# A change to a kernel

A Trainium2 kernel in Tile for eight cores. Each change is traced through the code before it is run; then its result is given, and at the end why.

## The inputs

From the reference program:

~~~python
D_MODEL = 2048
BATCH = 1
SEQ = 1024
DEPTH = 1
D_MIX = D_MODEL
POOL_WIDTH = D_MIX // 2
SSM_WIDTH = D_MIX - POOL_WIDTH
POOL_WINDOWS = (2, 4, 8, 16)
N_POOL_GROUPS = len(POOL_WINDOWS)
POOL_GROUP = POOL_WIDTH // N_POOL_GROUPS
SSM_GROUP = 16
N_SSM_GROUPS = SSM_WIDTH // SSM_GROUP
SSM_STATE = 64
PLE_DIM = 256
EPS = 1e-6
DT_MIN = 1e-3
DT_MAX = 1e-1
A_RE_MAX = -1e-4
kernel_name = "hybrid_pool_s5_parallel_heads"
_drawn_inputs = setup_float32
def setup_float32(seed: int = 0) -> dict:
    key = jax.random.key(0)
    ks = jax.random.split(key, 20)
    f32 = jnp.float32
    n = lambda k, shape, s: jax.random.normal(k, shape, f32) * s
    x = jax.random.normal(ks[0], (BATCH, SEQ, D_MODEL), f32)
    p = jax.random.normal(ks[1], (DEPTH, BATCH, SEQ, PLE_DIM), f32)
    norm_gain = 1.0 + n(ks[2], (DEPTH, D_MODEL), 0.02)
    w_in = n(ks[3], (DEPTH, D_MODEL, 2 * D_MIX), D_MODEL ** -0.5)
    w_pool = n(ks[4], (DEPTH, N_POOL_GROUPS, POOL_GROUP, POOL_GROUP), POOL_GROUP ** -0.5)
    pool_scale = 1.0 + n(ks[5], (DEPTH, POOL_WIDTH), 0.02)
    a_re = -0.5 + n(ks[6], (DEPTH, N_SSM_GROUPS, SSM_STATE), 0.01)
    a_im = (math.pi * jnp.arange(SSM_STATE, dtype=f32))[None, None, :] + n(
        ks[7], (DEPTH, N_SSM_GROUPS, SSM_STATE), 0.01)
    log_dt = jax.random.uniform(ks[8], (DEPTH, N_SSM_GROUPS), f32,
                                math.log(DT_MIN), math.log(DT_MAX))
    b_scale = (2.0 * SSM_GROUP) ** -0.5
    b_re = n(ks[9], (DEPTH, N_SSM_GROUPS, SSM_STATE, SSM_GROUP), b_scale)
    b_im = n(ks[10], (DEPTH, N_SSM_GROUPS, SSM_STATE, SSM_GROUP), b_scale)
    c_scale = SSM_STATE ** -0.5
    c_re = n(ks[11], (DEPTH, N_SSM_GROUPS, SSM_GROUP, SSM_STATE), c_scale)
    c_im = n(ks[12], (DEPTH, N_SSM_GROUPS, SSM_GROUP, SSM_STATE), c_scale)
    d_skip = n(ks[13], (DEPTH, SSM_WIDTH), 1.0)
    w_glu = n(ks[14], (DEPTH, SSM_WIDTH, 2 * SSM_WIDTH), SSM_WIDTH ** -0.5)
    w_out = n(ks[15], (DEPTH, D_MIX, D_MODEL), D_MIX ** -0.5)
    w_ple = n(ks[16], (DEPTH, PLE_DIM, D_MODEL), PLE_DIM ** -0.5)
    w_ple_gate = n(ks[17], (DEPTH, D_MODEL, D_MODEL), D_MODEL ** -0.5)
    final_gain = 1.0 + n(ks[18], (D_MODEL,), 0.02)
    return {"x": x, "p": p, "norm_gain": norm_gain, "w_in": w_in, "w_pool": w_pool,
            "pool_scale": pool_scale, "a_re": a_re, "a_im": a_im, "log_dt": log_dt,
            "b_re": b_re, "b_im": b_im, "c_re": c_re, "c_im": c_im, "d_skip": d_skip,
            "w_glu": w_glu, "w_out": w_out, "w_ple": w_ple, "w_ple_gate": w_ple_gate,
            "final_gain": final_gain}
def setup_float32(seed=0):
    import zlib
    import numpy as np
    out = dict(_drawn_inputs(seed))
    spreads = {}
    factors = {'norm_gain': 5.666,
     'pool_scale': 22.026,
     'a_re': 64.0,
     'a_im': 41.92,
     'log_dt': 42.184,
     'b_re': 58.896,
     'b_im': 58.88,
     'c_re': 59.28,
     'c_im': 58.264,
     'final_gain': 8.054,
     'p': 7.946,
     'w_ple': 7.938,
     'w_ple_gate': 8.0}
    for name, (base, spread) in spreads.items():
        noise = np.random.default_rng([zlib.crc32(name.encode()), seed]).standard_normal(out[name].shape)
        drawn = base * np.exp(spread * noise) if base else spread * noise
        out[name] = __import__('jax').numpy.asarray(drawn.astype(out[name].dtype))
    for name, factor in factors.items():
        out[name] = (out[name] * factor).astype(out[name].dtype)
    return out
def setup_inputs():
    return {k: jnp.asarray(v).astype(jnp.bfloat16) for k, v in setup_float32(0).items()}
~~~

## The kernel

This version passes the check below.

~~~python
import math
import numpy as np
from concourse import mybir, bass
from concourse.masks import make_identity
from concourse.libnrt import CoreAddress, get_dma_mask_from_physical, logical_to_physical_core_id
BF = mybir.dt.bfloat16
F32 = mybir.dt.float32
ACT = mybir.ActivationFunctionType
OP = mybir.AluOpType
RG = [list(range(8))]
ALL8 = ("core_a", "core_b", "hbm")
P = 128
MAGIC = 12582912.0
TWO_PI = 2.0 * math.pi
def input_shard_spec():
    return {
        "x": (None, ALL8, None),
        "p": (None, None, ALL8, None),
        "w_pool": (None, ("core_a", "core_b"), None, "hbm"),
        "pool_scale": (None, ALL8),
        "a_re": (None, ALL8, None),
        "a_im": (None, ALL8, None),
        "log_dt": (None, ALL8),
        "b_re": (None, ALL8, None, None),
        "b_im": (None, ALL8, None, None),
        "c_re": (None, ALL8, None, None),
        "c_im": (None, ALL8, None, None),
        "d_skip": (None, ALL8),
        "w_out": (None, None, ALL8),
        "w_ple": (None, None, ALL8),
        "w_ple_gate": (None, None, ALL8),
        "final_gain": (ALL8,),
    }
KEEP = {"w_ssm", "w_pf", "w_sg", "w_pg", "w_gl", "w_o", "w_pe", "w_g", "E1", "E2", "WV", "WS", "TB", "cosR", "sinR", "dec",
        "fg", "tab", "psc_raw", "ident", "mhalf", "F1", "Rk", "dk", "id16", "w_p2", "wpl", "wpT"}
def _core_table():
    t = np.zeros((8, 32), np.float32)
    for r in range(8):
        w = 2 << (r // 2)
        t[r, 0] = 1.0 / w
        for i in range(16):
            t[r, 1 + i] = w / min(i + 1, w)
    return t
def _split(v):
    c1 = np.float32(np.frombuffer(np.uint32(np.float32(v).view(np.uint32) & 0xFFFF0000).tobytes(), np.float32)[0])
    r = v - float(c1)
    c2 = np.float32(np.frombuffer(np.uint32(np.float32(r).view(np.uint32) & 0xFFFF0000).tobytes(), np.float32)[0])
    c3 = np.float32(r - float(c2))
    return float(c1), float(c2), float(c3)
def kernel(tc, ins, outs):
    nc = tc.nc
    out = outs[0]
    V, S, G, T, D = nc.vector, nc.scalar, nc.gpsimd, nc.tensor, nc.sync
    from contextlib import ExitStack
    with ExitStack() as es, ExitStack() as es2:
        pool = es.enter_context(tc.tile_pool(name="sb", bufs=1))
        ps = es.enter_context(tc.tile_pool(name="ps", bufs=1, space=bass.MemoryType.PSUM))
        cur = [pool]
        def sb(shape, dt, name, **kw):
            return (cur[0] if name not in KEEP else pool).tile(shape, dt, name=name, **kw)
        def acc(name):
            return ps.tile([P, 1024], F32, name=name, tag="acc", bufs=2)
        def sm(name, shape=None, dt=F32):
            return ps.tile(shape or [P, 512], dt, name=name, tag="sm", bufs=4)
        hn = [sb([P, 8, 512], BF, f"hn{q}") for q in range(4)]
        pT = sb([P, 2, 8, 128], BF, "pT")
        xc = sb([P, 8, 256], BF, "xc")
        gall = [sb([P, 8, 8, 128], BF, "gall")]
        yaall = [sb([P, 8, 512], BF, f"yaall{h}") for h in range(2)]
        yball = [sb([P, 8, 512], BF, f"yball{h}") for h in range(2)]
        hall = hn
        fin = [yaall[0], yball[0], yaall[1], yball[1]]
        fsm = [sb([P, 8, 2], F32, f"fsm{q}") for q in range(4)]
        shared = [*hn, pT, xc, *gall, *yaall, *yball, *fsm]
        early = ExitStack()
        cur[0] = early.enter_context(tc.tile_pool(name="early", bufs=1))
        es2.enter_context(tc.manual_schedule())
        SYNC = mybir.DependencyInfo(mybir.DependencyClass.Sync, mybir.DependencyReason.DATA)
        x_sb = sb([P, 2048], BF, "x_sb")
        for i in range(2):
            D.dma_start(out=x_sb[:, i * 1024:(i + 1) * 1024], in_=ins["x"][0, :, i * 1024:(i + 1) * 1024])
        one = sb([P, 1], F32, "one")
        V.memset(one[:], 1.0)
        dummy = sb([P, 1], F32, "dummy")
        S.activation(dummy[:], one[:], ACT.Exp)
        pidS = D.partition_id()
        w_in = ins["w_in"]
        def wslice(pid, blk, n, g=False, lo=0, nk=16):
            off = (pid >> 1) * 256 if g else pid * 128 + blk * 1024
            return w_in[0, lo * P:(lo + nk) * P, bass.ds(off, n)].rearrange("(k p) c -> p k c", p=P)
        ldt = sb([P, 8], BF, "ldt")
        S.dma_start(out=ldt[:], in_=ins["log_dt"][0, :].partition_broadcast(P))
        a_raw = sb([8, 2, 2, 64], BF, "a_raw")
        for i, nm in enumerate(("a_re", "a_im")):
            S.dma_start(out=a_raw[:, i, :, :], in_=ins[nm][0, :, :].unsqueeze(1).to_broadcast([8, 2, 64]))
        gn_raw = sb([16, 128], BF, "gn_raw")
        S.dma_start(out=gn_raw[:], in_=ins["norm_gain"][0, :].rearrange("(k p) -> k p", p=P))
        ident = sb([P, P], BF, "ident")
        make_identity(nc, ident[:])
        mhalf = sb([P, 1], F32, "mhalf")
        G.memset(mhalf[:], -0.5)
        c_raw = sb([P, 2, 2, 64], BF, "c_raw")
        b_raw = sb([P, 2, 8, 16], BF, "b_raw")
        for i, nm in enumerate(("c_re", "c_im")):
            G.dma_start(out=c_raw[:, i, :, :], in_=ins[nm][0, :, :, :].rearrange("g c n -> (g c) n").unsqueeze(1).to_broadcast([P, 2, 64]))
        for i, nm in enumerate(("b_re", "b_im")):
            for h in range(2):
                G.dma_start(out=b_raw[h * 64:(h + 1) * 64, i, :, :], in_=ins[nm][0, :, :, :].rearrange("g n c -> n g c"))
        w_ssm = sb([P, 16, 128], BF, "w_ssm", tag="wB")
        D.dma_start(out=w_ssm[:], in_=wslice(pidS, 2, 128))
        w_sg = sb([P, 16, 128], BF, "w_sg")
        D.dma_start(out=w_sg[:, 0:8], in_=wslice(pidS, 3, 128, lo=0, nk=8))
        dsk = sb([16, 8], BF, "dsk")
        D.dma_start(out=dsk[:], in_=ins["d_skip"][0, :].rearrange("(g c) -> c g", c=16))
        id16 = sb([16, 16], F32, "id16")
        TB = sb([P, 8, 128], BF, "TB")
        with tc.collective(replica_groups=RG, shared_outs=[t[:] for t in shared], sems=21) as cc:
            sems = list(cc.sems)
            def bcast(dst, src, sem, pat="R p f -> S p R f", a2a=False, wait=True, **kw):
                k = {"rearrange": pat} if a2a else {"repeat": pat}
                return cc.remote_dma_broadcast_einops(dst, src, remote_sem=sem, **k, **kw)
            ss = sb([P, 2], F32, "ss")
            junk = sb([P, 1024], BF, "junk", tag="ta")
            junk2 = sb([P, 1024], BF, "junk2", tag="tb")
            dt = sb([P, 8], F32, "dt")
            S.activation(dt[:], ldt[:], ACT.Exp)
            S.activation(junk[:], x_sb[:, 0:1024], ACT.Square, accum_out=ss[:, 0:1])
            aps = sm("aps", [P, 2, 8], BF)
            for i in range(2):
                T.transpose(aps[:, i, :], a_raw[:, i, :, :].rearrange("g h n -> g (h n)"), ident[:8, :8])
            lam_re = sb([P, 8], F32, "lam_re")
            lam_im = sb([P, 8], F32, "lam_im")
            V.tensor_scalar(lam_re[:], aps[:, 0, :], -1e-4, None, OP.min)
            V.tensor_copy(lam_im[:], aps[:, 1, :])
            Ad = sb([P, 8], F32, "Ad")
            ang = sb([P, 8], F32, "ang")
            V.tensor_mul(Ad[:], lam_re[:], dt[:])
            V.tensor_mul(ang[:], lam_im[:], dt[:])
            V.scalar_tensor_tensor(junk2[:], x_sb[:, 1024:2048], 1.0, x_sb[:, 1024:2048], OP.mult, OP.mult, accum_out=ss[:, 1:2])
            ms = sb([P, 1], F32, "ms")
            V.tensor_scalar(ms[:], ss[:, 0:1], ss[:, 1:2], None, OP.add)
            V.tensor_scalar(ms[:], ms[:], 1.0 / 2048, 1e-6, OP.mult, OP.add)
            rstd = sb([P, 1], F32, "rstd")
            G.tensor_tensor(rstd[:], ms[:], mhalf[:], OP.pow)
            tau = sb([P, 4, 8, 9], F32, "tau")
            G.iota(tau[:], [[0, 4], [0, 8], [1, 9]], base=0, channel_multiplier=0, allow_small_or_imprecise_dtypes=True)
            kio = sb([P, 8, 128], F32, "kio", tag="tc")
            G.iota(kio[:], [[0, 8], [1, 128]], base=0, channel_multiplier=0, allow_small_or_imprecise_dtypes=True)
            nrd = sb([P, 8], F32, "nrd")
            red = sb([P, 8], F32, "red")
            frac = sb([P, 8], F32, "frac")
            f8 = sb([P, 8], F32, "f8")
            n8 = sb([P, 8], F32, "n8")
            c1, c2, c3 = _split(TWO_PI)
            V.tensor_scalar(nrd[:], ang[:], 1.0 / TWO_PI, MAGIC, OP.mult, OP.add)
            V.tensor_scalar(nrd[:], nrd[:], MAGIC, None, OP.subtract)
            V.scalar_tensor_tensor(red[:], nrd[:], -c1, ang[:], OP.mult, OP.add)
            xn = sb([P, 2048], BF, "xn")
            gain = sb([P, 16], F32, "gain")
            gps = sm("gps", [P, 16], BF)
            T.transpose(gps[:], gn_raw[:], ident[:16, :16])
            xt = []
            for q in range(4):
                V.tensor_scalar(xn[:, q * 512:(q + 1) * 512], x_sb[:, q * 512:(q + 1) * 512], rstd[:, 0:1], None, OP.mult)
                if q == 0:
                    V.tensor_copy(gain[:], gps[:])
                tp = sm(f"xt{q}", [P, 4, 128], BF)
                for i in range(4):
                    kt = q * 4 + i
                    T.transpose(tp[:, i, :], xn[:, kt * 128:(kt + 1) * 128], ident[:])
                xt.append(tp)
            ht = [sb([P, 512], BF, f"ht{q}") for q in range(4)]
            def evac(q):
                if q % 2 == 0:
                    return V.tensor_mul(ht[q][:].rearrange("p (i t) -> p i t", i=4), xt[q][:], gain[:, q * 4:q * 4 + 4].unsqueeze(2).to_broadcast([P, 4, 128]))
                for i in range(4):
                    r = S.activation(ht[q][:, i * 128:(i + 1) * 128], xt[q][:, i, :], ACT.Copy, scale=gain[:, q * 4 + i:q * 4 + i + 1])
                return r
            def send(q):
                inc = bcast(hn[q][:], ht[q][:], sems[q])
                cc.wait_inc(sems[q], inc, acquire=[hn[q][:]])
            evac(0)
            ev1 = evac(1)
            V.scalar_tensor_tensor(red[:], nrd[:], -c2, red[:], OP.mult, OP.add)
            V.scalar_tensor_tensor(red[:], nrd[:], -c3, red[:], OP.mult, OP.add)
            V.tensor_scalar(frac[:], red[:], 1.0 / TWO_PI, None, OP.mult)
            send(0)
            mg_in = sb([P, 8, 9], F32, "mg_in")
            V.tensor_mul(mg_in[:], tau[:, 0, :, :], Ad[:].unsqueeze(2).to_broadcast([P, 8, 9]))
            V.tensor_scalar(f8[:], frac[:], 8.0, None, OP.mult)
            V.tensor_scalar(n8[:], f8[:], MAGIC, MAGIC, OP.add, OP.subtract)
            V.tensor_sub(f8[:], f8[:], n8[:])
            mag = sb([P, 8, 9], F32, "mag")
            S.activation(mag[:], mg_in[:], ACT.Exp)
            S.activation(dummy[:], mag[:, 0, 0:1], ACT.Silu)
            send(1)
            evac(2)
            send(2)
            ev3 = evac(3)
            G.tensor_mul(kio[:], kio[:], f8[:].unsqueeze(2).to_broadcast([P, 8, 128]))
            send(3)
            inc = bcast(xc[:], x_sb[:], sems[5], "R p (S c) -> S p R c", a2a=True)
            cc.wait_inc(sems[5], inc, acquire=[xc[:]])
            kr = sb([P, 8, 128], F32, "kr", tag="td")
            G.tensor_scalar(kr[:], kio[:], MAGIC, MAGIC, OP.add, OP.subtract)
            G.tensor_sub(kio[:], kio[:], kr[:])
            cps = sm("cps", [P, 2, 128], BF)
            for i in range(2):
                T.transpose(cps[:, i, :], c_raw[:, i].rearrange("p h n -> p (h n)"), ident[:])
            cT = sb([P, 2, 8, 16], F32, "cT")
            ld = D.dma_start(out=w_sg[:, 8:16], in_=wslice(pidS, 3, 128, lo=8, nk=8))
            tc.add_manual_dep(ld.ins, ev3.ins.name, SYNC)
            w_p2 = sb([P, 16, 256], BF, "w_p2", tag="wA")
            ld = D.dma_start(out=w_p2[:], in_=wslice(pidS, 0, 256, True))
            tc.add_manual_dep(ld.ins, ev3.ins.name, SYNC)
            wpl = sb([P, 2, 128], BF, "wpl")
            D.dma_start(out=wpl[:], in_=ins["w_pool"][0, 0, :, :].rearrange("(k p) c -> p k c", p=P))
            p_sb = sb([P, 256], BF, "p_sb")
            D.dma_start(out=p_sb[:], in_=ins["p"][0, 0, :, :])
            psc_raw = sb([P, 1], BF, "psc_raw")
            D.dma_start(out=psc_raw[:], in_=ins["pool_scale"][0, :].rearrange("(p o) -> p o", o=1))
            fg = sb([P, 256], BF, "fg")
            D.dma_start(out=fg[:], in_=ins["final_gain"][:].partition_broadcast(P))
            w_pg = sb([P, 16, 128], BF, "w_pg")
            D.dma_start(out=w_pg[:], in_=wslice(pidS, 1, 128))
            def proj(dst, w, q):
                for h in range(2):
                    for i in range(4):
                        kt = q * 4 + i
                        T.matmul(dst[:, h * 512:(h + 1) * 512], lhsT=w[:, kt, :],
                                 rhs=hn[q][:, 4 * h:4 * h + 4, i * 128:(i + 1) * 128],
                                 start=(kt == 0), stop=(kt == 15))
            a_s = acc("a_s")
            a_g = acc("a_g")
            ph = sb([P, 4], F32, "ph")
            for i, (lo, hi) in enumerate(((0.25, 0.5), (0.5, 0.75), (0.25, 0.0), (0.5, 0.25))):
                V.memset(ph[0:64, i:i + 1], lo)
                V.memset(ph[64:128, i:i + 1], hi)
            th1 = sb([P, 2, 8], F32, "th1")
            th2 = sb([P, 2, 8], F32, "th2")
            V.tensor_scalar(th1[:, 0], frac[:], 0.25, None, OP.add)
            V.tensor_copy(th1[:, 1], frac[:])
            V.tensor_scalar(th2[:], th1[:], MAGIC, MAGIC, OP.add, OP.subtract)
            V.tensor_sub(th1[:], th1[:], th2[:])
            sc = sb([P, 2, 8], F32, "sc")
            S.activation(sc[:], th1[:], ACT.Sin, scale=6.283185)
            tt = sb([P, 4, 8, 9], F32, "tt")
            t2 = sb([P, 4, 8, 9], F32, "t2")
            V.tensor_mul(tt[:], tau[:], frac[:].unsqueeze(1).unsqueeze(3).to_broadcast([P, 4, 8, 9]))
            V.tensor_add(tt[:], tt[:], ph[:].unsqueeze(2).unsqueeze(3).to_broadcast([P, 4, 8, 9]))
            V.tensor_scalar(t2[:], tt[:], MAGIC, MAGIC, OP.add, OP.subtract)
            V.tensor_sub(tt[:], tt[:], t2[:])
            cs4 = sb([P, 4, 8, 9], F32, "cs4")
            S.activation(cs4[:], tt[:], ACT.Sin, scale=6.283185)
            nre = sb([P, 8], F32, "nre")
            nim = sb([P, 8], F32, "nim")
            den = sb([P, 8], F32, "den")
            tq = sb([P, 8], F32, "tq")
            tr = sb([P, 8], F32, "tr")
            qre = sb([P, 8], F32, "qre")
            qim = sb([P, 8], F32, "qim")
            V.tensor_mul(den[:], lam_re[:], lam_re[:])
            V.tensor_mul(tq[:], lam_im[:], lam_im[:])
            V.tensor_mul(nre[:], sc[:, 0], mag[:, :, 1])
            V.tensor_mul(nim[:], sc[:, 1], mag[:, :, 1])
            V.tensor_add(den[:], den[:], tq[:])
            V.tensor_scalar(nre[:], nre[:], 1.0, None, OP.subtract)
            V.reciprocal(den[:], den[:])
            V.tensor_mul(qre[:], nre[:], lam_re[:])
            V.tensor_mul(tq[:], nim[:], lam_im[:])
            V.tensor_mul(qim[:], nim[:], lam_re[:])
            V.tensor_mul(tr[:], nre[:], lam_im[:])
            V.tensor_add(qre[:], qre[:], tq[:])
            V.tensor_sub(qim[:], qim[:], tr[:])
            V.tensor_mul(qre[:], qre[:], den[:])
            V.tensor_mul(qim[:], qim[:], den[:])
            V.tensor_mul(cs4[:], cs4[:], mag[:].unsqueeze(1).to_broadcast([P, 4, 8, 9]))
            Y1 = sb([P, 8, 8], F32, "Y1")
            Y2 = sb([P, 8, 8], F32, "Y2")
            ty = sb([P, 8, 8], F32, "ty")
            tz = sb([P, 8, 8], F32, "tz")
            qreb = qre[:].unsqueeze(2).to_broadcast([P, 8, 8])
            qimb = qim[:].unsqueeze(2).to_broadcast([P, 8, 8])
            V.tensor_mul(Y1[:], cs4[:, 2, :, 0:8], qreb)
            V.tensor_mul(ty[:], cs4[:, 3, :, 0:8], qimb)
            V.tensor_mul(Y2[:], cs4[:, 3, :, 0:8], qreb)
            V.tensor_mul(tz[:], cs4[:, 2, :, 0:8], qimb)
            V.tensor_add(Y1[:], Y1[:], ty[:])
            V.tensor_sub(Y2[:], Y2[:], tz[:])
            F1 = sb([P, 8, 8, 16], BF, "F1")
            f1a = sb([P, 8, 8, 16], F32, "f1a", tag="ta")
            f1b = sb([P, 8, 8, 16], F32, "f1b", tag="tb")
            for j in range(8):
                V.tensor_mul(f1a[:, :, j, :], b_raw[:, 0], Y1[:, :, 7 - j:8 - j].to_broadcast([P, 8, 16]))
                (V if j < 3 else G).tensor_mul(f1b[:, :, j, :], b_raw[:, 1], Y2[:, :, 7 - j:8 - j].to_broadcast([P, 8, 16]))
            V.tensor_copy(cT[:].rearrange("p i g c -> p i (g c)"), cps[:])
            V.tensor_add(F1[:], f1a[:], f1b[:])
            S.activation(one[:], one[:], ACT.Copy)
            sinR = sb([P, 1024], BF, "sinR")
            cosR = sb([P, 1024], BF, "cosR")
            S.activation(sinR[:], kio[:].rearrange("p g k -> p (g k)"), ACT.Sin, scale=6.283185)
            hpi = sb([P, 1], F32, "hpi")
            V.memset(hpi[:], math.pi / 2)
            S.activation(kr[:], kio[:], ACT.Abs)
            S.activation(cosR[:], kr[:].rearrange("p g k -> p (g k)"), ACT.Sin, scale=-6.283185, bias=hpi[:])
            dec = sb([P, 8, 128], F32, "dec")
            V.tensor_copy(dec[:], mag[:, :, 8:9].to_broadcast([P, 8, 128]))
            V.memset(dec[:, :, 0:1], 0.0)
            warm = sm("warm")
            for i in range(7):
                T.matmul(warm[:], lhsT=ident[:], rhs=xn[:, 0:512], start=True, stop=True)
            proj(a_s, w_ssm, 0)
            proj(a_g, w_sg, 0)
            proj(a_s, w_ssm, 1)
            proj(a_s, w_ssm, 2)
            proj(a_s, w_ssm, 3)
            proj(a_g, w_sg, 1)
            WV = sb([P, 8, 128], BF, "WV")
            WS = sb([P, 8, 128], BF, "WS")
            wvp = sm("wvp", [P, 8, 128], BF)
            for g in range(8):
                T.transpose(wvp[:, g, :], F1[:, g].rearrange("p j c -> p (j c)"), ident[:])
            S.activation(WV[:], wvp[:], ACT.Copy)
            S.activation(WS[:, :, 0:64], wvp[:, :, 64:128], ACT.Copy)
            S.activation(WS[:, :, 64:128], wvp[:, :, 0:64], ACT.Copy, scale=-1.0)
            E1 = sb([P, 8, 9, 16], BF, "E1")
            E2 = sb([P, 8, 9, 16], BF, "E2")
            e1 = sb([P, 8, 9, 16], F32, "e1", tag="ta")
            e2 = sb([P, 8, 9, 16], F32, "e2", tag="tb")
            cre = cT[:, 0].unsqueeze(2).to_broadcast([P, 8, 9, 16])
            cim = cT[:, 1].unsqueeze(2).to_broadcast([P, 8, 9, 16])
            X1 = cs4[:, 0].unsqueeze(3).to_broadcast([P, 8, 9, 16])
            X2 = cs4[:, 1].unsqueeze(3).to_broadcast([P, 8, 9, 16])
            V.tensor_mul(e1[:], cre, X1)
            G.tensor_mul(e2[:], cim, X2)
            e3 = sb([P, 8, 9, 16], F32, "e3", tag="te")
            e4 = sb([P, 8, 9, 16], F32, "e4", tag="tf")
            G.tensor_mul(e4[:], cim, X1)
            V.tensor_add(E1[:], e1[:], e2[:])
            V.tensor_mul(e3[:], cre, X2)
            make_identity(nc, id16[:])
            dkf = sb([16, 8], F32, "dkf")
            dk = sb([16, 8, 16], F32, "dk")
            G.tensor_copy(dkf[:], dsk[:])
            G.tensor_mul(dk[:], id16[:].unsqueeze(1).to_broadcast([16, 8, 16]), dkf[:].unsqueeze(2).to_broadcast([16, 8, 16]))
            V.tensor_sub(E2[:], e3[:], e4[:])
            G.memset(TB[:], 0.0)
            pp = sm("pp", [P, 2, 128], BF)
            for i in range(2):
                T.transpose(pp[:, i, :], p_sb[:, i * 128:(i + 1) * 128], ident[:])
            pt_s = sb([P, 256], BF, "pt_s")
            S.copy(pt_s[:], pp[:].rearrange("p a b -> p (a b)"))
            inc = bcast(pT[:], pt_s[:].rearrange("p (a t) -> p a t", a=2), sems[4], "R p a t -> S p a R t")
            cc.wait_inc(sems[4], inc, acquire=[pT[:]])
            pidG = G.partition_id()
            tab_d = nc.inline_tensor(_core_table(), name="core_tab")
            tab = sb([P, 32], F32, "tab")
            G.dma_start(out=tab[:], in_=tab_d[bass.ds(pidG, 1), :].squeeze(0).partition_broadcast(P))
            early.close()
            cur[0] = es2.enter_context(tc.tile_pool(name="late", bufs=1, reuse_waits="tile"))
            us = sb([P, 1024], BF, "us", tag="zb")
            S.copy(us[:, 0:512], a_s[:, 0:512])
            V.tensor_copy(us[:, 512:1024], a_s[:, 512:1024])
            proj(a_g, w_sg, 2)
            tk = sm("tk", [P, 8, 128], BF)
            ut = sb([P, 8, 8, 16], BF, "ut", tag="zc")
            for j in range(8):
                T.transpose(tk[:, j, :], us[:, bass.ds(j, 128, 8)], ident[:])
            V.tensor_copy(ut[:].rearrange("p g j c -> p j g c"), tk[:].rearrange("p j (g c) -> p j g c", g=8))
            xT = [sb([P, 1024], BF, f"xT{ct}") for ct in range(2)]
            for ct in range(2):
                xp = sm("xp", [P, 8, 128], BF)
                for R in range(8):
                    T.transpose(xp[:, R, :], xc[:, R, ct * 128:(ct + 1) * 128], ident[:])
                S.copy(xT[ct][:].rearrange("p (j k) -> p k j", j=8), xp[:].rearrange("p r (k j) -> p (r k) j", j=8))
            up = sm("up", [P, 8, 128], BF)
            for g in range(8):
                T.transpose(up[:, g, :], ut[:, g].rearrange("p j c -> p (j c)"), ident[:])
            U = sb([P, 8, 128], BF, "U")
            V.tensor_copy(U[:], up[:])
            zb = sb([P, 1024], BF, "zb", tag="zb")
            zc = sb([P, 8, 128], BF, "zc", tag="zc")
            zs = sb([P, 8, 128], BF, "zs")
            m1 = sb([P, 1024], F32, "m1", tag="m1")
            m2 = sb([P, 1040], F32, "m2", tag="m2")
            for h in range(2):
                vp = sm("vp")
                vs = sm("vs")
                for g4 in range(4):
                    g = h * 4 + g4
                    T.matmul(vp[:, g4 * 128:(g4 + 1) * 128], lhsT=WV[:, g, :], rhs=U[:, g, :], start=True, stop=True)
                    T.matmul(vs[:, g4 * 128:(g4 + 1) * 128], lhsT=WS[:, g, :], rhs=U[:, g, :], start=True, stop=True)
                sl = slice(h * 512, (h + 1) * 512)
                V.tensor_mul(m1[:, sl], vp[:], cosR[:, sl])
                V.tensor_mul(m2[:, sl], vs[:], sinR[:, sl])
                V.tensor_add(m1[:, sl], m1[:, sl], m2[:, sl])
                V.tensor_tensor_scan(zb[:, sl], dec[:, 4 * h:4 * h + 4, :].rearrange("p g k -> p (g k)"), m1[:, sl], 0.0, OP.mult, OP.add)
                V.tensor_mul(zc[:, 4 * h:4 * h + 4].rearrange("p g k -> p (g k)"), zb[:, sl], cosR[:, sl])
                (G if h == 0 else V).tensor_mul(zs[:, 4 * h:4 * h + 4].rearrange("p g k -> p (g k)"), zb[:, sl], sinR[:, sl])
            wpT = sb([P, 2, 2048], BF, "wpT", tag="wC")
            for kq in range(4):
                fp = sm("fp", [P, 2, 512], BF)
                for i in range(4):
                    for c in range(2):
                        kt = kq * 4 + i
                        T.transpose(fp[:, c, i * 128:(i + 1) * 128], w_p2[:, kt, c * 128:(c + 1) * 128], ident[:])
                S.copy(wpT[:, :, kq * 512:(kq + 1) * 512], fp[:])
            proj(a_g, w_sg, 3)
            Rk = sb([16, 8, 128], BF, "Rk")
            for hf in range(2):
                kp = sm("kp", [16, 4, 128])
                for g4 in range(4):
                    g = hf * 4 + g4
                    T.matmul(kp[:, g4, :], lhsT=F1[:, g, 7, :], rhs=E1[:, g, 0:8, :].rearrange("p t c -> p (t c)"), start=True, stop=True)
                gs = slice(hf * 4, hf * 4 + 4)
                V.tensor_add(Rk[:, gs, 0:16], kp[:, :, 0:16], dk[:, gs, :])
                S.copy(Rk[:, gs, 16:128], kp[:, :, 16:128])
            for j in range(8):
                D.dma_start(out=TB[j * 16:(j + 1) * 16, :, j * 16:128], in_=Rk[:, :, 0:(8 - j) * 16])
            sgs = sb([P, 1024], BF, "sgs")
            for h in range(2):
                S.activation(sgs[:].rearrange("p (j k) -> p k j", j=8)[:, 64 * h:64 * h + 64, :],
                             a_g[:, h * 512:(h + 1) * 512].rearrange("p (k j) -> p k j", j=8), ACT.Silu)
            cs = sb([P, 16 + 1024], F32, "cs", tag="m2")
            ones = sb([P, 1024], BF, "ones")
            G.memset(ones[:], 1.0)
            G.memset(cs[:, 0:16], 0.0)
            w_pf = sb([P, 16, 128], BF, "w_pf")
            for kq in range(4):
                fp2 = sm("fp2", [P, 4, 128])
                for i in range(4):
                    kt = kq * 4 + i
                    for c in range(2):
                        T.matmul(fp2[:, i, :], lhsT=wpT[:, c, kt * 128:(kt + 1) * 128], rhs=wpl[:, c, :], start=(c == 0), stop=(c == 1))
                S.copy(w_pf[:, kq * 4:(kq + 1) * 4, :], fp2[:])
            w_gl = sb([P, 8, 2, 128], BF, "w_gl", tag="wB")
            for i in range(2):
                D.dma_start(out=w_gl[:, :, i, :], in_=ins["w_glu"][0, :, bass.ds(pidS * 128 + i * 1024, 128)].rearrange("(k p) c -> p k c", p=P))
            w_pe = sb([P, 2, 256], BF, "w_pe")
            D.dma_start(out=w_pe[:], in_=ins["w_ple"][0, :, :].rearrange("(k p) c -> p k c", p=P))
            w_o = sb([P, 16, 256], BF, "w_o", tag="wC")
            D.dma_start(out=w_o[:], in_=ins["w_out"][0, :, :].rearrange("(k p) c -> p k c", p=P))
            w_g = sb([P, 16, 256], BF, "w_g", tag="wA")
            D.dma_start(out=w_g[:], in_=ins["w_ple_gate"][0, :, :].rearrange("(k p) c -> p k c", p=P))
            a_p = acc("a_p")
            for q in range(4):
                proj(a_p, w_pf, q)
            tot = []
            def ssm_out(h):
                yp = sm("yp")
                for g4 in range(4):
                    g = h * 4 + g4
                    b0 = g4 * 128
                    T.matmul(yp[:, b0:b0 + 128], lhsT=TB[:, g, :], rhs=U[:, g, :], start=True, stop=False)
                    T.matmul(yp[:, b0 + 1:b0 + 128], lhsT=E1[:, g, 1:9, :].rearrange("p t c -> p (t c)"), rhs=zc[:, g, 0:127], start=False, stop=False)
                    T.matmul(yp[:, b0 + 1:b0 + 128], lhsT=E2[:, g, 1:9, :].rearrange("p t c -> p (t c)"), rhs=zs[:, g, 0:127], start=False, stop=True)
                for g4 in range(4):
                    g = h * 4 + g4
                    gl = sb([P, 128], BF, f"gl{g}")
                    S.activation(gl[:], yp[:, g4 * 128:g4 * 128 + 128], ACT.Gelu_apprx_tanh)
                    tot.append(bcast(gall[0][g * 16:(g + 1) * 16], gl[:].rearrange_multi_partition("(j c) k -> j c k", c=16), sems[6], "R j c k -> S c j R k"))
            ssm_out(0)
            ssm_out(1)
            cc.wait_inc(sems[6], sum(tot), acquire=[t[:] for t in gall])
            psc = sb([P, 1], F32, "psc")
            V.tensor_copy(psc[:], psc_raw[:])
            V.tensor_tensor_scan(cs[:, 16:], ones[:], a_p[:], 0.0, OP.mult, OP.add)
            pidV = V.partition_id()
            win = sb([P, 1024], F32, "win", tag="m1")
            V.tensor_sub(win[:], cs[:, 16:], cs[:, bass.ds(nc.s_assert_within(16 - (1 << ((pidV >> 1) + 1)), 0, 14), 1024)])
            V.tensor_mul(win[:, 0:16], win[:, 0:16], tab[:, 1:17])
            V.scalar_tensor_tensor(win[:], win[:], tab[:, 0:1], a_p[:], OP.mult, OP.subtract)
            a_q = acc("a_q")
            for q in range(4):
                proj(a_q, w_pg, q)
            pgs = sb([P, 1024], BF, "pgs")
            for h in range(2):
                S.activation(pgs[:, h * 512:(h + 1) * 512], a_q[:, h * 512:(h + 1) * 512], ACT.Silu)
            ya = sb([P, 1024], BF, "ya")
            V.scalar_tensor_tensor(ya[:].rearrange("p (j k) -> p k j", j=8), win[:].rearrange("p (k j) -> p k j", j=8), psc[:, 0:1],
                                   pgs[:].rearrange("p (k j) -> p k j", j=8), OP.mult, OP.mult)
            inc = sum(bcast(yaall[h][:], ya[:, h * 512:(h + 1) * 512], sems[7]) for h in range(2))
            cc.wait_inc(sems[7], inc, acquire=[t[:] for t in yaall])
            ple = sb([P, 8, 256], BF, "ple")
            for b in range(0, 8, 2):
                pp_ = sm("plep", [P, 2, 256])
                for i in range(2):
                    for k2 in range(2):
                        T.matmul(pp_[:, i, :], lhsT=pT[:, k2].rearrange("p r t -> p (r t)")[:, bass.ds(b + i, 128, 8)], rhs=w_pe[:, k2, :], start=(k2 == 0), stop=(k2 == 1))
                S.activation(ple[:, b:b + 2, :], pp_[:], ACT.Copy, scale=0.5)
            th = sb([P, 1024], F32, "th", tag="m1")
            tg = sb([P, 1040], F32, "tg", tag="m2")
            for h in range(2):
                ag = acc(f"ag{h}")
                for ct in (1, 0):
                    for R in range(8):
                        T.matmul(ag[:, ct * 512:ct * 512 + 512], lhsT=w_gl[:, R, ct, :], rhs=gall[0][:, 4 * h:4 * h + 4, R, :],
                                 start=(R == 0), stop=(R == 7))
                sl = slice(h * 512, (h + 1) * 512)
                S.activation(th[:, sl], ag[:, 512:1024], ACT.Tanh, scale=0.5)
                V.scalar_tensor_tensor(tg[:, sl], th[:, sl], 1.0, ag[:, 0:512], OP.add, OP.mult)
                yb = sb([P, 512], BF, f"yb{h}")
                V.scalar_tensor_tensor(yb[:], tg[:, sl], 0.5, sgs[:, sl], OP.mult, OP.mult)
                inc = bcast(yball[h][:], yb[:], sems[8 + h])
                cc.wait_inc(sems[8 + h], inc, acquire=[yball[h][:]])
            hnat = sb([P, 8, 256], BF, "hnat")
            for h in range(2):
                hT = sb([P, 2, 512], BF, f"hT{h}")
                for ct in range(2):
                    o_ = sm(f"ao{h}{ct}")[:]
                    for R in range(8):
                        T.matmul(o_, lhsT=w_o[:, R, ct * 128:(ct + 1) * 128], rhs=yaall[h][:, R, :], start=(R == 0), stop=False)
                    for R in range(8):
                        T.matmul(o_, lhsT=w_o[:, 8 + R, ct * 128:(ct + 1) * 128], rhs=yball[h][:, R, :], start=False, stop=(R == 7))
                    V.tensor_add(hT[:, ct, :], o_, xT[ct][:, h * 512:(h + 1) * 512])
                inc = sum(bcast(hall[2 * h + ct][:], hT[:, ct, :], sems[10 + h]) for ct in range(2))
                cc.wait_inc(sems[10 + h], inc, acquire=[hall[2 * h + ct][:] for ct in range(2)])
                hp = sm("hp", [P, 4, 256], BF)
                for b in range(4):
                    for ct in range(2):
                        T.transpose(hp[:, b, ct * 128:(ct + 1) * 128], hT[:, ct, b * 128:(b + 1) * 128], ident[:])
                V.tensor_copy(hnat[:, 4 * h:4 * h + 4, :], hp[:])
            def gate(q):
                fs = sb([P, 2, 256], BF, f"fs{q}")
                sqs = sb([P, 2], F32, f"sqs{q}")
                for i in range(2):
                    b = q * 2 + i
                    gp = sm("gp", [P, 256])
                    for R in range(8):
                        for ct in range(2):
                            T.matmul(gp[:], lhsT=hall[2 * (b // 4) + ct][:, R, (b % 4) * 128:(b % 4 + 1) * 128], rhs=w_g[:, R * 2 + ct, :],
                                     start=(R == 0 and ct == 0), stop=(R == 7 and ct == 1))
                    t_ = cur[0].tile([P, 256], F32, name="t_", bufs=2)
                    S.activation(t_[:], gp[:], ACT.Tanh, scale=0.5)
                    V.scalar_tensor_tensor(t_[:], t_[:], 1.0, ple[:, b, :], OP.add, OP.mult)
                    V.tensor_add(t_[:], t_[:], hnat[:, b, :])
                    j_ = cur[0].tile([P, 256], BF, name="j_", bufs=2)
                    S.activation(j_[:], t_[:], ACT.Square, accum_out=sqs[:, i:i + 1])
                    V.tensor_mul(fs[:, i, 0:256], t_[:], fg[:])
                for arm in tc.SwitchCoreId([mybir.EngineType.Pool], n=128):
                    rank = arm.logical % 8
                    root = logical_to_physical_core_id(arm.logical - rank, 0)
                    to = CoreAddress.from_physical(root)
                    masks = [get_dma_mask_from_physical(logical_to_physical_core_id(arm.logical - rank + r, 0), root) for r in range(8)]
                    cc.remote_dma(fin[q][:, rank, :], fs[:].rearrange("p a b -> p (a b)"), remote_sem=sems[12 + q],
                                  pid=to.pnc, routing_id=to.rid, dma_engine_mask=masks[rank])
                    if rank == 0:
                        cc.wait_inc(sems[12 + q], sum(bin(m).count("1") for m in masks), acquire=[fin[q][:]])
                inc2 = bcast(fsm[q][:], sqs[:], sems[16 + q])
                cc.wait_inc(sems[16 + q], inc2, acquire=[fsm[q][:]])
            def finish(q):
                fv = fin[q][:].rearrange("p r (b c) -> p r b c", b=2)
                for i in range(2):
                    b = q * 2 + i
                    st = cur[0].tile([P, 1], F32, name="st", bufs=2)
                    V.reduce_sum(st[:], fsm[q][:, :, i], axis=mybir.AxisListType.X)
                    V.tensor_scalar(st[:], st[:], 1.0 / 2048, 1e-6, OP.mult, OP.add)
                    G.tensor_tensor(st[:], st[:], mhalf[:], OP.pow)
                    ob = cur[0].tile([P, 8, 256], BF, name="ob", bufs=2)
                    V.tensor_scalar(ob[:], fv[:, :, i, :], st[:, 0:1], None, OP.mult)
                    D.dma_start(out=out[0, bass.ds(b, 128, 8), :], in_=ob[:].rearrange("p r c -> p (r c)"))
            for q in range(4):
                gate(q)
                if q:
                    finish(q - 1)
            finish(3)
~~~

## The check

Each version is built for the chip and then run in the instruction-level simulator with its race detector on. The run must end, and the outputs must be finite and agree with the reference within bounds. A version can fail by a data race, a semaphore race, a deadlock, NaN or inf, wrong values, a read of memory that it has not written, or a refusal by the build. The simulator fills memory that was never written with NaN and refuses most reads of bytes that still belong to an earlier tile. Tile gives a tile its slot at its first write; tiles of one tag take their slots in the order in which the code first writes them, while other ready work may be reordered; a deadlock over slots is found when the kernel is built.

## Change 1, to the kernel above

~~~diff
--- before.py
+++ after.py
@@ -70,11 +70,13 @@
         yball = [sb([P, 8, 512], BF, f"yball{h}") for h in range(2)]
         hall = hn
         fin = [yaall[0], yball[0], yaall[1], yball[1]]
-        fsm = [sb([P, 8, 2], F32, f"fsm{q}") for q in range(4)]
-        shared = [*hn, pT, xc, *gall, *yaall, *yball, *fsm]
+        fsa = sb([P, 4, 8, 2], F32, "fsa")
+        fsm = [fsa[:, q] for q in range(4)]
+        shared = [*hn, pT, xc, *gall, *yaall, *yball, fsa]
         early = ExitStack()
         cur[0] = early.enter_context(tc.tile_pool(name="early", bufs=1))
         es2.enter_context(tc.manual_schedule())
+        V.memset(fsa[:], 1.0)
         SYNC = mybir.DependencyInfo(mybir.DependencyClass.Sync, mybir.DependencyReason.DATA)
         x_sb = sb([P, 2048], BF, "x_sb")
         for i in range(2):
@@ -542,22 +544,23 @@
                     root = logical_to_physical_core_id(arm.logical - rank, 0)
                     to = CoreAddress.from_physical(root)
                     masks = [get_dma_mask_from_physical(logical_to_physical_core_id(arm.logical - rank + r, 0), root) for r in range(8)]
-                    cc.remote_dma(fin[q][:, rank, :], fs[:].rearrange("p a b -> p (a b)"), remote_sem=sems[12 + q],
-                                  pid=to.pnc, routing_id=to.rid, dma_engine_mask=masks[rank])
+                    for dst, src in ((fin[q][:, rank, :], fs[:].rearrange("p a b -> p (a b)")), (fsm[q][:, rank, :], sqs[:])):
+                        cc.remote_dma(dst, src, remote_sem=sems[12 + q], pid=to.pnc, routing_id=to.rid, dma_engine_mask=masks[rank])
                     if rank == 0:
-                        cc.wait_inc(sems[12 + q], sum(bin(m).count("1") for m in masks), acquire=[fin[q][:]])
-                inc2 = bcast(fsm[q][:], sqs[:], sems[16 + q])
-                cc.wait_inc(sems[16 + q], inc2, acquire=[fsm[q][:]])
+                        cc.wait_inc(sems[12 + q], 2 * sum(bin(m).count("1") for m in masks), acquire=[fin[q][:], fsm[q]])
             def finish(q):
                 fv = fin[q][:].rearrange("p r (b c) -> p r b c", b=2)
+                st = sb([P, 2], F32, f"st{q}")
+                V.reduce_sum(st[:], fsm[q].rearrange("p r i -> p i r"), axis=mybir.AxisListType.X)
+                V.tensor_scalar(st[:], st[:], 1.0 / 2048, 1e-6, OP.mult, OP.add)
+                G.tensor_tensor(st[:], st[:], mhalf[:].to_broadcast([P, 2]), OP.pow)
                 for i in range(2):
                     b = q * 2 + i
-                    st = cur[0].tile([P, 1], F32, name="st", bufs=2)
-                    V.reduce_sum(st[:], fsm[q][:, :, i], axis=mybir.AxisListType.X)
-                    V.tensor_scalar(st[:], st[:], 1.0 / 2048, 1e-6, OP.mult, OP.add)
-                    G.tensor_tensor(st[:], st[:], mhalf[:], OP.pow)
                     ob = cur[0].tile([P, 8, 256], BF, name="ob", bufs=2)
-                    V.tensor_scalar(ob[:], fv[:, :, i, :], st[:, 0:1], None, OP.mult)
+                    if i == 0:
+                        V.tensor_scalar(ob[:], fv[:, :, i, :], st[:, i:i + 1], None, OP.mult)
+                    else:
+                        S.activation(ob[:], fv[:, :, i, :], ACT.Copy, scale=st[:, i:i + 1])
                     D.dma_start(out=out[0, bass.ds(b, 128, 8), :], in_=ob[:].rearrange("p r c -> p (r c)"))
             for q in range(4):
                 gate(q)
~~~

### Trace

1. Hunks in the diff's order.
 - Hunk 1: four tiles `fsm{q}` [P,8,2] F32 become one `fsa` [P,4,8,2] with views `fsm[q] = fsa[:, q]`. `shared` holds `fsa`, and `V.memset(fsa[:], 1.0)` comes before the collective.
 - Hunk 2, in `gate`: the `bcast` of `sqs` on `sems[16 + q]` and its wait go. A second `cc.remote_dma` per arm sends `sqs` to the root's `fsm[q][:, rank, :]` on `sems[12 + q]`. The rank 0 wait doubles and also acquires `fsm[q]`.
 - Hunk 3, in `finish`: one `st{q}` [P,2] replaces the tag `st` with two buffers. There is one `reduce_sum`, one `tensor_scalar` and one pow for both columns. The second `ob` is written by ScalarE.

2. Names and shapes. `fsa` is made while `cur[0]` is `pool`, so it outlives `early`, whose pool opens later. `fsa[:, q]` is [P,8,2], 16 fp32 or 64 bytes, at byte offset 64·q: 0, 64, 128, 192. `fsm[q][:, rank, :]` is [P,2], 8 bytes at 8·rank. For q=0 rank 0 that is bytes 0–7. For q=2 rank 3 it is bytes 152–159, and for q=3 rank 7 bytes 248–255. The source `sqs[:]` is [P,2] F32, so dtype and shape match. Partitions come from dim 0 alone. Indexing an access pattern a second time is already done with `fv[:, :, i, :]`.

3. Who writes `fsa` before it is read on cores 1 to 7? The destination is `root`, and `root` is `logical_to_physical_core_id(arm.logical - rank, 0)`, so only rank 0 receives. The others run `finish` too, because it lies outside the switch. They read the memset value: sum 8.0, 8/2048 + 1e-6 ≈ 0.003907, power −0.5 ≈ 16. Their `fin[q]` is the old `yaall` or `yball` content, acquired earlier through `sems[7]` and `sems[8 + h]`. So those reads are of written, finite bytes. In the code before the change `fin` also went to the root alone, so the real rows of `out` come from the root.

4. Can the root's memset land after a peer's 8 bytes? The memset is a VectorE instruction of the root, ahead of every other one there. A peer sends `sqs0` only after `gate(0)`, whose matmuls read `hall[0]` and `hall[1]`, acquired on `sems[10]` with contributions from all eight cores. The root's contribution is `hT`, written by `V.tensor_add` on the same VectorE. The Trainium skill's PSUM page says that queue is strict FIFO, and its vector page says a following op starts once the pipeline has emptied unless it is not held. Between the memset and that add lie hundreds of VectorE instructions, many waited on by other engines. The memset also stands before the collective that hands `fsa[:]` to the peers. How the collective's ready signal is formed is not printed, but the causal chain from the root's VectorE to the sender exists without it. This closes on `V.tensor_add(hT[:, ct, :], ...)` followed by the `sems[10 + h]` wait.

5. Semaphore counts. With m_r = popcount(masks[r]), the rank r arm now issues two DMAs, each using `dma_engine_mask=masks[rank]`, so it adds 2·m_r to the root's `sems[12 + q]`. Over r = 0..7 the total is 2·Σm_r, exactly the wait value. If every mask had two bits, that is 2·16 = 32 against a wait of 32. Could a partial sum satisfy it, say all `fs` transfers and half of the `sqs` ones? No, since the value is the full total, and the DMA page of the Trainium skill says only the full count means that all data landed. Each q has its own semaphore, 12 to 15, with one wait each, so no later round fills an earlier count. Could the small payload produce fewer increments? Both sources span 128 partitions, so the outer dimension is alike. The inside of `remote_dma` is not printed, but the mask is the same argument.

6. Which waits vanish with the removed broadcast? The one on `sems[16 + q]` guarded only `fsm[q]`, on every core. Did it also protect `fin` reuse? For q=0 the root's `yaall[0]` is overwritten. Its last reads are the h=0 `w_o` matmuls, which precede the root's `hT0` send, and every sender needs that in `gate(0)`. For q=1, `yball[0]` has the same reader. For q=2 and 3, `b // 4` is 1, so the sender needs `hall[2]` and `hall[3]`, which the root sends after reading `yaall[1]` and `yball[1]`. None of this went through `fsm`.

7. Deadlock over Pool order? On the root the queue meets switch 0, switch 1, pow of `finish(0)`, switch 2, and so on up to `finish(3)`. The wait in switch q needs the peers' `gate(q)`, and a peer's `gate(q)` needs `hall`, `w_g`, `ple`, `hnat`, `fg` and its own engines. No peer waits for the root's gate any more. The ScalarE activation in `finish(q-1)` stands after `gate(q)`'s tanh and square in the queue, and waits on `st{q-1}`, hence on switch q−1, already issued. The cycle does not form.

8. Sources of the new DMA: `sqs[:, 0:1]` and `sqs[:, 1:2]` come from `S.activation(j_..., accum_out=...)`, both before the arm, and `sqs{q}` is a separate tile per q. Nothing rewrites it while the transfer flies.

9. Reads of `fsm[q]` on the root: `V.reduce_sum(st[:], fsm[q].rearrange("p r i -> p i r"), ...)` follows the switch whose rank 0 arm acquires `fsm[q]`. The input view is [P,2,8] with steps 1 and 2, and reducing X sums over r, leaving [P,2]. So st[:, i] = Σ_r sqs_r[:, i], the former value. `finish(0)` reads bytes 0–63 while round 1 and later land in bytes 64 and up, so they are disjoint.

10. Operand legality. `mhalf[:].to_broadcast([P, 2])` is a step of 0 in SBUF, read by GpSimd, with no PSUM touched. In-place pow on [P,2] is elementwise, and each core handles its own partitions. The ScalarE copy takes a [P,1] fp32 scale and bf16 SBUF input and output, 8×256 elements. Copy with such a scale already appears in `evac`, and the Trainium skill lists copy among the functions in every table set.

11. Slots of `ob`: two buffers, eight tiles, first writes alternating VectorE (i=0) and ScalarE (i=1). Tile 2 (q=1, i=0) reuses slot 0 after the DMA of tile 0. Tile 3 reuses slot 1 after the DMA of tile 1. First-write order follows the code, and the DMAs each read only their own tile. `st0`..`st3` are separate, a few dozen bytes more than two `st` slots, while `fsa` keeps the former 256 bytes. The space sum is skipped.

12. Weighing: no fault followed from any step. The riskiest new access is the root's `reduce_sum` of `fsm[q]`, closed by `cc.wait_inc(sems[12 + q], 2 * sum(...), acquire=[fin[q][:], fsm[q]])`. On the peers it is closed by `V.memset(fsa[:], 1.0)`. The remaining doubt is the builder's treatment of a memset shared tile and partial acquires. The forecast is that the version passes.

Verdict before the run: it passes the check (chance of passing: 86 in 100).

### Result

The version passed the check.

## Why change 1 passed

A near version read memory that it had not written, or went out of bounds:

~~~text
concourse.bass_interp.WorkerFailure: Worker process crashed during simulation: 2 (exit code 1), 3 (exit code 1), 4 (exit code 1), 5 (exit code 1), 6 (exit code 1), 7 (exit code 1), 8 (exit code 1)
Worker 2 raised RuntimeError: Attempt to read data for sbuf tensor fsm0_111 (id: 17) accessed memory that's uninitialized
(The other workers' errors are in this exception's `raised`, and on stderr.)
~~~

From that version to this one:

~~~diff
--- before.py
+++ after.py
@@ -71,9 +71,11 @@
         hall = hn
         fin = [yaall[0], yball[0], yaall[1], yball[1]]
-        fsm = [sb([P, 8, 2], F32, f"fsm{q}") for q in range(4)]
-        shared = [*hn, pT, xc, *gall, *yaall, *yball, *fsm]
+        fsa = sb([P, 4, 8, 2], F32, "fsa")
+        fsm = [fsa[:, q] for q in range(4)]
+        shared = [*hn, pT, xc, *gall, *yaall, *yball, fsa]
         early = ExitStack()
         cur[0] = early.enter_context(tc.tile_pool(name="early", bufs=1))
         es2.enter_context(tc.manual_schedule())
+        V.memset(fsa[:], 1.0)
         SYNC = mybir.DependencyInfo(mybir.DependencyClass.Sync, mybir.DependencyReason.DATA)
         x_sb = sb([P, 2048], BF, "x_sb")
@@ -546,9 +548,9 @@
                         cc.remote_dma(dst, src, remote_sem=sems[12 + q], pid=to.pnc, routing_id=to.rid, dma_engine_mask=masks[rank])
                     if rank == 0:
-                        cc.wait_inc(sems[12 + q], 2 * sum(bin(m).count("1") for m in masks), acquire=[fin[q][:], fsm[q][:]])
+                        cc.wait_inc(sems[12 + q], 2 * sum(bin(m).count("1") for m in masks), acquire=[fin[q][:], fsm[q]])
             def finish(q):
                 fv = fin[q][:].rearrange("p r (b c) -> p r b c", b=2)
                 st = sb([P, 2], F32, f"st{q}")
-                V.reduce_sum(st[:], fsm[q][:].rearrange("p r i -> p i r"), axis=mybir.AxisListType.X)
+                V.reduce_sum(st[:], fsm[q].rearrange("p r i -> p i r"), axis=mybir.AxisListType.X)
                 V.tensor_scalar(st[:], st[:], 1.0 / 2048, 1e-6, OP.mult, OP.add)
                 G.tensor_tensor(st[:], st[:], mhalf[:].to_broadcast([P, 2]), OP.pow)
~~~

The place most likely to break is `V.reduce_sum(st[:], fsm[q]...)` on the seven cores that are not the root. `finish` stands outside the switch, so every core runs it, yet the small DMA goes only to `root`, and the removed `bcast(fsm[q][:], sqs[:], sems[16 + q])` had been what filled `fsm` everywhere. `cc.wait_inc` sits in the `rank == 0` arm; it declares a count and writes no bytes. `V.memset(fsa[:], 1.0)` gives those seven cores written, finite data.

The near version has four separate `fsm{q}` tiles and no memset. Its message names `fsm0_111` as uninitialized in worker 2, and workers 2 to 8 crash while worker 1 does not: seven of the eight cores fail and one does not, as a root-only push predicts. Worker 1 is likely rank 0. The message names the buffer but no instruction; the reader is likely the `reduce_sum` in `finish(0)`.

On the root, the memset cannot overwrite arriving sums. A peer sends `sqs` only after reading `hall`, which needs the root's `hT`, a later VectorE result. The doubled count then covers both transfers per rank. The deciding rule, that VectorE may not read SBUF memory never written, is the checker's, shown by the message; the root-only destination is in the code.

On a chip. No chip run of this version is shown, and a pass in the simulator leaves that open.

The trace in hindsight. The forecast was right. Step 3 decided it: it asked who writes `fsa` on the seven other cores and closed on the memset, whose absence is the near version's fault.

Step 4 is false in "hundreds of VectorE instructions": 109 printed `V` compute calls, with loops unrolled, lie between the memset and the first `hT` add. The ordering argument still holds. Step 7 is false in treating "The wait in switch q" as a stop the Pool queue meets: `wait_inc` here executes nothing and holds no engine; later accesses of `fin[q]` and `fsm[q]` wait.

Step 5 rested on the unprinted inside of `remote_dma`. The pass settles, for the simulator, the doubts left in step 12 about the shared memset and the partial acquire.

To carry over. When a broadcast to all cores becomes a push to one root, check every read of the destination that all cores still execute, and name what writes those bytes on the cores that no longer receive. If a memset supplies them, also check that it precedes the first remote arrival on the root.
